# A change to a kernel

A Trainium2 kernel in raw Bass. Each change is traced through the code before it is run; then its result is given, and at the end why.

## The inputs

From the reference program:

~~~python
D_MODEL = 1024
BATCH = 1
SEQ = 512
DEPTH = 1
N_META = 16
ATTN_HEADS = 4
ATTN_HEAD_DIM = 64
ATTN_VALUE_DIM = 2 * ATTN_HEAD_DIM
ATTN_WIDTH = ATTN_HEADS * ATTN_VALUE_DIM
CONV_WIDTH = D_MODEL - ATTN_WIDTH
CONV_K = 3
MIX_WIDTH = ATTN_WIDTH + CONV_WIDTH
IN_PROJ_WIDTH = 3 * ATTN_WIDTH + 3 * CONV_WIDTH
N_EXPERTS = 16
EC_CAPACITY_FACTOR = 2
D_FF_EXPERT = 2 * D_MODEL
ROPE_THETA = 10000.0
Q_BLOCK = 128
NORM_EPS = 1e-6
DEPTH_2 = 2
CHUNK = 64
N_MEM = 256
N_A_LAYERS = DEPTH_2 // 2
N_B_LAYERS = DEPTH_2 - N_A_LAYERS
EPS = 1e-6
M_HEADS = 4
M_HEAD_DIM = D_MODEL // M_HEADS
M_WIDTH = M_HEADS * M_HEAD_DIM
CONV_W = 4
B_HEADS = 8
QK_NOPE = 128
QK_ROPE = 64
QK_HEAD = QK_NOPE + QK_ROPE
V_HEAD = 128
B_WIDTH = B_HEADS * V_HEAD
Q_LORA = 384
KV_LORA = 256
MEM_HEADS = 4
MEM_HEAD_DIM = 128
MEM_WIDTH = MEM_HEADS * MEM_HEAD_DIM
A_IN = 2 * M_WIDTH + 3 * M_WIDTH + 2 * M_HEADS + 2 * MEM_WIDTH
B_IN = Q_LORA + B_WIDTH + 2 * MEM_WIDTH
A_MIX = M_WIDTH + MEM_WIDTH
def setup_inputs(seed=0):
    out = dict(first_inputs(seed))
    for name, value in second_inputs(seed + 1).items():
        if name != "x":
            out[name + "_2"] = value
    return out
def setup_inputs(seed=0):
    import zlib
    import numpy as np
    out = dict(_drawn_inputs(seed))
    spreads = {}
    factors = {'lambda_q1': 8.0,
     'attn_subln_g': 4.578,
     'ffn_norm_g': 4.658,
     'a_norm_2': 6.581,
     'a_conv_b_2': 64.0,
     'a_ig_bias_2': 200.0,
     'a_h_norm_2': 8.0,
     'b_norm_2': 8.0,
     'b_q_lat_norm_2': 8.0,
     'b_q_gain_2': 8.0,
     'kv_norm_2': 8.0,
     'kv_lat_norm_2': 8.0,
     'k_gain_2': 8.0,
     'mem_norm_2': 8.0,
     'mem_q_gain_2': 8.0,
     'mem_k_gain_2': 8.0}
    for name, (base, spread) in spreads.items():
        noise = np.random.default_rng([zlib.crc32(name.encode()), seed]).standard_normal(out[name].shape)
        drawn = base * np.exp(spread * noise) if base else spread * noise
        out[name] = __import__('jax').numpy.asarray(drawn.astype(out[name].dtype))
    for name, factor in factors.items():
        out[name] = (out[name] * factor).astype(out[name].dtype)
    return out
~~~

## The kernel

This version passes the check below. Parts that the changes do not touch are left out, as marked.

~~~python
from contextlib import ExitStack
import numpy as np
import concourse.bass as bass
from concourse import mybir
F32 = mybir.dt.float32
F32R = mybir.dt.float32r
U32 = mybir.dt.uint32
ALU = mybir.AluOpType
ACT = mybir.ActivationFunctionType
AX = mybir.AxisListType
P = 128
D = 1024
KD = D // P
META = 16
SEQ = 512
L1 = META + SEQ
TILES1 = [(i * P, min(P, L1 - i * P)) for i in range(-(-L1 // P))]
TILES2 = [(i * P, P) for i in range(SEQ // P)]
HALF1 = L1 // 2
EPS = 1e-6
LAM_INIT = 0.2
AH, AV = 4, 128
# ... lines 23 to 27 left out
MEM = 256
MH, MDH = 4, 256
MW = MH * MDH
MEMH, MEMD = 4, 128
BH = 8
NOPE, ROPE = 128, 64
# ... lines 34 to 36 left out
SLOT = 2048
# ... lines 38 to 50 left out
    ident = np.eye(P)
# ... lines 52 to 59 left out
    after = (i[:, None] > i[None, :])
# ... lines 61 to 73 left out
        def step(ins):
            self.count += 1
            ins.then_inc(self.sem, 1)
            engine.wait_ge(self.sem, self.count)
# ... lines 78 to 82 left out
        self.ps = ctx.enter_context(nc.psum_tensor("ps", [P, 8, 512], F32))
        self.ring_at = 16640
# ... lines 85 to 93 left out
        self.ident = self.masks[:, 0:P]
        self.rot = self.masks[:, P:2 * P]
        self.upto = self.masks[:, 2 * P:3 * P]
        self.after = self.masks[:, 3 * P:4 * P]
# ... lines 98 to 113 left out
        self.taken = 0
# ... lines 115 to 130 left out
    def at(self, name, shape, offset, dt=F32):
        return self.nc.alloc_sbuf_tensor_at(name, shape, dt, offset=offset)
# ... lines 133 to 137 left out
    def area(self, name, shape, offset, dt=F32):
        assert self.arena + offset + 4 * int(np.prod(shape[1:])) <= 229344, name
        return self.at(name, shape, self.arena + offset, dt)
# ... lines 141 to 180 left out
    def send_experts(self, sp, upto):
        while self.experts_sent < upto:
            n = self.experts_sent
            self.expert_load(sp, 12 + n if n < 8 else n - 8, 0, n % NPIECE)
            self.experts_sent += 1
# ... lines 186 to 194 left out
    nc, ps = m.nc, m.ps
    nt = len(tiles)
    normed = m.at(f"{name}_normed", [P, 2, D], temp)
    junk = m.at(f"{name}_junk", [P, D], temp + 8 * D)
    ss = m.at(f"{name}_ss", [P, 3, nt], temp + 12 * D)
# ... lines 200 to 203 left out
    turned = m.sem(f"{name}_turned")
# ... lines 205 to 263 left out
        self.ready = m.sem(f"{name}_ready")
        self.out = {"act": m.sem(f"{name}_act_took"), "dve": m.sem(f"{name}_dve_took")}
        self.units = []
# ... lines 267 to 279 left out
        pair = 2 * (n % self.pairs)
        ps = self.m.ps
# ... lines 282 to 289 left out
    def products(self, pe, after=None):
# ... lines 291 to 320 left out
    def take(self, which, engine, step):
        for n, (j, u, name, count) in enumerate(self.units):
            if name != which:
                continue
            engine.wait_ge(self.ready, n + 1)
            ins = self.jobs[j]["take"](step, u, self.psum(n))
            if ins is None:
                engine.sem_inc(self.out[which], 1)
            else:
                ins.then_inc(self.out[which], 1)
    def send(self, sp, ahead=2):
        self.m.send_blocks(sp, self.first + len(self.jobs) + ahead)
class SplitGemm:
# ... lines 334 to 342 left out
        self.ready = m.sem(f"{name}_ready")
        self.out = {"act": m.sem(f"{name}_act_took"), "dve": m.sem(f"{name}_dve_took")}
        self.steps, self.units, self.first_unit, self.first_step = [], [], [], []
# ... lines 346 to 371 left out
        bank = self.m.ps[:, n % 8, :]
# ... lines 373 to 392 left out
    def products(self, pe):
        m, s = self.m, 0
        for j, job in enumerate(self.jobs):
# ... lines 396 to 401 left out
            for k in range(k_tiles):
                w, a = self.w_split[s % self.ns], self.a_split[s % self.ns]
                pe.wait_ge(self.low, 2 * s + 2)
                for u in range(n_units):
# ... lines 406 to 408 left out
                    for i, (x, y) in enumerate(((0, 0), (0, 1), (1, 0))):
                        if job["kind"] == "features":
                            lhs, rhs = w[:, x, u * P:(u + 1) * P], a[:, y, 0:tokens]
                        else:
                            t0, rows = job["tiles"][u]
                            lhs, rhs = a[:, x, t0:t0 + rows], w[:, y, 0:cols]
# ... lines 415 to 440 left out
    def take(self, which, engine, n):
        j, u, _, _, done, _ = self.units[n]
        engine.wait_ge(*done)
        ins = self.jobs[j]["take"](None, u, self.psum(n))
        if ins is None:
            engine.sem_inc(self.out[which], 1)
        else:
            ins.then_inc(self.out[which], 1)
    def split(self, which, engine, after=None):
# ... lines 450 to 461 left out
    def send(self, sp, ahead=2):
# ... lines 463 to 479 left out
def setup_stage(m, h, turns, rows, names):
    nc, ps, dram = m.nc, m.ps, m.dram
# ... lines 482 to 487 left out
    turned = m.sem("gains_turned")
    sums = m.sem("lambda_sums_ready")
    exps = m.sem("lambda_exps_ready")
    m.tokens_loaded = m.sem("tokens_loaded")
    m.turns_loaded = m.sem("turns_loaded")
    at, m.col_of, loads = 0, {}, []
# ... lines 494 to 502 left out
    with nc.Block() as block:
        @block.sync
        def _(sp):
# ... lines 506 to 518 left out
            for i, name in enumerate(("a_ig_bias_2", "a_fg_bias_2")):
                sp.dma_start(m.gate_bias[:, MH * i:MH * (i + 1)],
                             dram[name].to_broadcast([P, MH])).then_inc(small, 16)
            sp.dma_start(turns[:], dram["turns"]).then_inc(m.turns_loaded, 16)
            m.send_blocks(sp, 2)
            sp.wait_ge(m.tokens_loaded, 16 * (1 + len(TILES1)))
            sp.wait_ge(m.turns_loaded, 16)
        @block.tensor
        def _(pe):
# ... lines 528 to 530 left out
            ins.then_inc(turned, 1)
        @block.vector
        def _(dve):
# ... lines 534 to 542 left out
            dve.wait_ge(turned, 1)
            step(nc.vector.tensor_copy(m.cols[:], ps[:, 0:2, 0:P]))
            dve.wait_ge(exps, 1)
# ... lines 546 to 548 left out
        def _(act):
            act.wait_ge(sums, 2)
            nc.scalar.activation(ls[:, 2:4], ls[:, 0:2], ACT.Exp).then_inc(exps, 1)
def projection_stage(m, hn, qk, v, raw, turns, rot_work):
    nc, ps = m.nc, m.ps
    halved = lambda t: t.rearrange("p (a b) -> p a b", a=2)
    scale = 64.0 ** -0.5
    def take_qk(block):
        def take(step, u, psum):
            return nc.scalar.activation(halved(qk[:, 4 * block + u, :]), psum, ACT.Copy,
                                        scale=scale if block == 0 else 1.0)
# ... lines 560 to 562 left out
    def take_raw(part):
        def take(step, u, psum):
            return nc.scalar.activation(halved(raw[:, 4 * part + u, :]), psum, ACT.Copy)
        return take
    takes = [("features", take_qk(0)), ("features", take_qk(1)), ("tokens", take_v)] + [
        ("features", take_raw(i)) for i in range(3)]
    jobs = [dict(kind=kind, act=hn, tiles=TILES1, engine="act", take=take) for kind, take in takes]
    g = Gemm(m, "in1", jobs, pairs=3)
    rotated = m.sem("in1_rotated")
    rot_taken = m.sem("in1_rot_taken")
    with nc.Block() as block:
# ... lines 574 to 580 stand in the diff
                pe.wait_ge(g.out["act"], n + 1)
                if n >= 1:
                    pe.wait_ge(rot_taken, n)
                for a in range(2):
                    ins = pe.matmul(ps[:, 6 + a, 0:HALF1], m.rot, qk[:, n, a * HALF1:(a + 1) * HALF1],
# ... lines 586 to 589 left out
        def _(act):
            g.take("act", act, m.act_steps.on(act))
        @block.vector
        def _(dve):
            step = m.dve_steps.on(dve)
            for n in range(8):
                dve.wait_ge(rotated, n + 1)
                nc.vector.tensor_tensor(halved(rot_work[:, n % 2, :]), ps[:, 6:8, 0:HALF1],
                                        halved(turns[:, 1, :]), ALU.mult).then_inc(rot_taken, 1)
                step(nc.vector.tensor_tensor(qk[:, n, :], qk[:, n, :], turns[:, 0, :], ALU.mult))
                dve.wait_ge(rot_taken, n + 1)
                step(nc.vector.tensor_tensor(qk[:, n, :], qk[:, n, :], rot_work[:, n % 2, :], ALU.add))
# ... lines 602 to 614 stand in the diff
    scored = m.sem("da_scored")
    maxed = m.sem("da_maxed")
    q_ready = m.sem("da_q_ready")
    exped = m.sem("da_exped")
    mixed_ready = m.sem("da_weights")
    turned = m.sem("da_turned")
    pt_ready = m.sem("da_pt_ready")
    summed = m.sem("da_summed")
    o_ready = m.sem("da_o_ready")
    squared = m.sem("da_squared")
    root = m.sem("da_root")
    scaled = m.sem("da_scaled")
# ... lines 627 to 633 stand in the diff
            def scores(u):
# ... lines 635 to 669 stand in the diff
                    ins = pe.transpose(ps[:, t % 4, h * P:h * P + n], o[0:n, t, h, :], m.ident[0:n, 0:n])
                ins.then_inc(o_turned, 1)
# ... lines 672 to 674 left out
        def _(dve):
            step = m.dve_steps.on(dve)
            nc.vector.memset(ss[:], 1.0).then_inc(cleared, 1)
            dve.wait_ge(cleared, 1)
# ... lines 679 to 685 stand in the diff
                step(nc.vector.tensor_scalar(e[0:n, b, 1, :], e[0:n, b, 1, :], st[0:n, b, 6:7], None, ALU.mult))
                nc.vector.scalar_tensor_tensor(out=e[0:n, b, 0, :], in0=e[0:n, b, 0, :], scalar=st[0:n, b, 4:5],
                                               in1=e[0:n, b, 1, :], op0=ALU.mult,
                                               op1=ALU.add).then_inc(mixed_ready, 1)
            def squares(u):
                h, t = units[u]
                n = TILES1[t][1]
                dve.wait_ge(o_ready, u + 1)
                nc.vector.tensor_tensor_reduce(
                    out=junk[0:n, :], in0=o[0:n, t, h, :], in1=o[0:n, t, h, :], scale=1.0 / AV, scalar=0.0,
# ... lines 696 to 712 stand in the diff
                nc.vector.tensor_tensor(o[0:n, t], o[0:n, t], spread(ss[0:n, 2, t * AH:(t + 1) * AH], AV),
                                        ALU.mult).then_inc(scaled, 1)
            for t, (t0, n) in enumerate(TILES1):
                dve.wait_ge(o_turned, t + 1)
# ... lines 717 to 747 stand in the diff
        def _(pool):
            step = m.pool_steps.on(pool)
            g = nc.gpsimd
            g.memset(qz[:], 0.0).then_inc(q_ready, 1)
            pool.wait_ge(q_ready, 1)
            def queries(u):
                h, t = units[u]
                t0, n = TILES1[t]
                if u >= 3:
                    pool.wait_ge(scored, 2 * (u - 2))
                for i in range(2):
                    d = slice(64 * i, 64 * i + 64)
                    g.tensor_copy(qz[d, u % 3, i, 0:n], qk[d, h, t0:t0 + n]).then_inc(q_ready, 1)
# ... lines 761 to 778 left out
def out_stage(m, name, mixed, x, tiles, slots, ahead=2):
    def take(c):
        def f(step, u, psum):
            to = x[0:tiles[u][1], u, c * 512:(c + 1) * 512]
            return m.nc.vector.tensor_tensor(to, psum, to, ALU.add)
        return f
    SplitGemm(m, name, [dict(kind="tokens", act=mixed, tiles=tiles, engine="dve", take=take(c))
                        for c in range(2)], slots).stage(ahead)
def router_stage(m, hn, at):
    nc, ps = m.nc, m.ps
    nt = len(TILES1)
    w = m.area("router_w", [P, KD, NE], at)
    aff = m.area("router_aff", [P, nt, NE], at + 512)
    st = m.area("router_st", [P, 3, 8], at + 832)
# ... lines 793 to 799 left out
    exped = m.sem("router_exped")
    normed = m.sem("router_normed")
    turned = m.sem("router_turned")
    picked = m.sem("router_picked")
    picks_turned = m.sem("router_picks_turned")
    with nc.Block() as block:
# ... lines 806 to 810 left out
        def _(pe):
# ... lines 812 to 821 left out
            ins.then_inc(turned, 1)
            pe.wait_ge(picked, 1)
            pe.transpose(ps[0:CAP, 0, 0:NE], vals[:, 0:CAP], m.ident[0:NE, 0:NE])
            pe.transpose(ps[0:CAP, 0, NE:2 * NE], idxf[:, 0:CAP], m.ident[0:NE, 0:NE]).then_inc(picks_turned, 1)
        @block.vector
        def _(dve):
# ... lines 828 to 833 left out
            nc.vector.tensor_tensor(aff[:], aff[:], spread(st[:, 0, 0:nt], NE), ALU.subtract).then_inc(shifted, 1)
            dve.wait_ge(exped, 1)
            step(nc.vector.tensor_reduce(st[:, 1, 0:nt], aff[:], AX.X, ALU.add))
            step(nc.vector.reciprocal(st[:, 2, 0:nt], st[:, 1, 0:nt]))
            nc.vector.tensor_tensor(aff[:], aff[:], spread(st[:, 2, 0:nt], NE), ALU.mult).then_inc(normed, 1)
            dve.wait_ge(turned, 1)
# ... lines 840 to 853 left out
        def _(act):
            act.wait_ge(shifted, 1)
            nc.scalar.activation(aff[:], aff[:], ACT.Exp).then_inc(exped, 1)
def experts_stage(m, at):
    nc, ps = m.nc, m.ps
# ... lines 859 to 878 left out
    turned = m.sem("ex_hidden_turned")
# ... lines 880 to 932 left out
            def turn(unit):
                for k in range(KD):
                    ins = pe.transpose(ps[:, 6 + k // 4, (k % 4) * CAP:(k % 4 + 1) * CAP],
                                       hid[:, k * P:(k + 1) * P], m.ident[0:CAP, 0:CAP])
                ins.then_inc(turned, 1)
# ... lines 938 to 983 left out
            def take_turned(unit):
                act.wait_ge(turned, unit + 1)
                nc.scalar.activation(h_part[0][:].rearrange("p (a k) c -> p a (k c)", a=2),
                                     ps[:, 6:8, 0:4 * CAP], ACT.Copy).then_inc(h_high, 1)
# ... lines 988 to 1105 left out
def final_norm_stage(m, x, at):
    nc = m.nc
    grow = m.area("fin_gain", [P, D], at)
    junk = m.area("fin_junk", [P, D], at + 4096)
    ss = m.area("fin_ss", [P, 3, 4], at + 8192)
# ... lines 1111 to 1114 left out
    with nc.Block() as block:
# ... lines 1116 to 1122 left out
        def _(dve):
            step = m.dve_steps.on(dve)
            for t in range(4):
                dve.wait_ge(loaded[t], 16)
                nc.vector.tensor_tensor_reduce(
                    out=junk[:], in0=x[:, t, :], in1=x[:, t, :], scale=1.0 / D, scalar=0.0,
                    op0=ALU.mult, op1=ALU.add, accum_out=ss[:, 0, t:t + 1]).then_inc(squared, 1)
# ... lines 1130 to 1137 left out
        def _(act):
            act.wait_ge(squared, 4)
            nc.scalar.activation(ss[:, 1, :], ss[:, 0, :], ACT.Sqrt, bias=m.eps[:, 0:1]).then_inc(root, 1)
def group_norm_stage(m, name, jobs, at):
    nc, ps = m.nc, m.ps
    n_ss = sum(j["src"].shape[1] * j["src"].shape[2] for j in jobs)
    ss = m.area(f"{name}_ss", [P, 3, n_ss], at)
    junk = m.area(f"{name}_junk", [P, 512], at + -(-12 * n_ss // 32) * 32)
# ... lines 1146 to 1148 left out
    turned = m.sem(f"{name}_turned")
    taken = m.sem(f"{name}_taken")
    work, c = [], 0
    for j in jobs:
        _, nt, g, width = j["src"].shape
# ... lines 1154 to 1156 left out
    with nc.Block() as block:
        @block.vector
        def _(dve):
# ... lines 1160 to 1166 left out
            nc.vector.tensor_copy(ss[:, 2, :], ss[:, 0, :]).then_inc(squared, 1)
            dve.wait_ge(root, 1)
            step(nc.vector.reciprocal(ss[:, 2, :], ss[:, 1, :]))
            for j, t, g, width, c in work:
                x = j["src"][:, t]
                nc.vector.tensor_tensor(x, x, spread(ss[:, 2, c:c + g], width), ALU.mult).then_inc(scaled, 1)
            for n, (j, t, g, width, c) in enumerate(work):
                dve.wait_ge(turned, n + 1)
# ... lines 1175 to 1180 left out
                ins.then_inc(taken, 1)
        @block.scalar
        def _(act):
            act.wait_ge(squared, 1)
            nc.scalar.activation(ss[:, 1, :], ss[:, 0, :], ACT.Sqrt, bias=m.eps[:, 0:1]).then_inc(root, 1)
        @block.tensor
        def _(pe):
            for n, (j, t, g, width, c) in enumerate(work):
                pe.wait_ge(scaled, n + 1)
                if n >= 8:
                    pe.wait_ge(taken, n - 7)
                x = j["src"][:, t].rearrange("p g w -> p (g w)")
                for i in range(g * width // P):
                    ins = pe.transpose(ps[:, n % 8, i * P:(i + 1) * P], x[:, i * P:(i + 1) * P], m.ident)
# ... lines 1195 to 1203 stand in the diff
    ready = m.sem(f"{name}_ready")
    turned = m.sem(f"{name}_turned")
    pt_ready = m.sem(f"{name}_pt_ready")
    summed = m.sem(f"{name}_summed")
    taken = m.sem(f"{name}_taken")
    nu = len(units)
    with nc.Block() as block:
# ... lines 1211 to 1220 stand in the diff
                pe.wait_ge(ready, u + 1)
# ... lines 1222 to 1228 stand in the diff
                pe.wait_ge(pt_ready, u + 1)
                if u >= 2:
# ... lines 1231 to 1289 stand in the diff
                 values=[mv[:, s, h * P:(h + 1) * P] for s in range(MEM // P)],
                 y=y[:, 8 + h, t * P:(t + 1) * P])
            for h in range(MEMH) for t in range(4)]
def memory_stage(m, mem_t, mk_tok, mvs, slots):
    nc = m.nc
    tiles = [(0, P), (P, P)]
    def take(dst):
        def f(step, u, psum):
            return nc.scalar.activation(dst[:, u, :], psum, ACT.Copy)
        return f
# ... lines 1300 to 1302 left out
def mlstm_in_stage(m, hn, qk, v, y, mq, gates, at):
# ... lines 1304 to 1316 left out
    def finish(n):
        act.wait_ge(conv_done, n + 1)
        act.activation(qk[:, n, :], acc[:, n % 2, :], ACT.Silu,
                       bias=m.col("a_conv_b", n)).then_inc(silu_done, 1)
    def take_qk(block):
        def f(step, u, psum):
# ... lines 1323 to 1327 left out
            act.activation(raw[:, n % 3, 3:], psum, ACT.Copy).then_inc(raw_ready, 1)
# ... lines 1329 to 1356 left out
    takes = {"qk": ("features", take_qk), "v": ("tokens", take_v), "o": ("features", take_o),
# ... lines 1358 to 1400 left out
            g.split("dve", dve, after)
def mlstm_stage(m, qk, v, gates, ht, y, at):
    nc, ps = m.nc, m.ps
# ... lines 1404 to 1419 stand in the diff
    ln_ready = m.sem("xl_ln")
    lf_ready = m.sem("xl_lf")
# ... lines 1422 to 1425 left out
    maxed = m.sem("xl_maxed")
    exped = m.sem("xl_exped")
    p_ready = m.sem("xl_p_ready")
    den_ready = m.sem("xl_den_ready")
    turned = m.sem("xl_turned")
    pt_ready = m.sem("xl_pt_ready")
    summed = m.sem("xl_summed")
    h_ready = m.sem("xl_h_ready")
# ... lines 1434 to 1438 left out
    nu = len(units)
    QS = MDH ** -0.5
    with nc.Block() as block:
# ... lines 1442 to 1445 left out
        def _(pe):
# ... lines 1447 to 1452 left out
            def scores(u):
                h, t = units[u]
                w = (t + 1) * P
                if u >= 2:
                    pe.wait_ge(p_ready, u - 1)
                pe.wait_ge(b_ready, h + 1)
                for i in range(t, -1, -1):
                    ins = pe.matmul(ps[:, u % 2, 0:(i + 1) * P], m.upto if i == t else m.ones,
                                    b[:, i, 0:(i + 1) * P], start=(i == t), stop=(i == 0))
                ins.then_inc(decayed, 1)
                for k in range(2):
                    ins = pe.matmul(ps[:, 2 + u % 2, 0:w], qk[:, 2 * h + k, t * P:(t + 1) * P],
                                    qk[:, 8 + 2 * h + k, 0:w], start=(k == 0), stop=(k == 1))
                ins.then_inc(scored, 1)
# ... lines 1467 to 1476 stand in the diff
                pe.wait_ge(pt_ready, u + 1)
                if u == 0:
                    pe.wait_ge(b_ready, 1)
                if u >= 2:
                    pe.wait_ge(h_ready, u - 1)
                for s in range(t + 1):
# ... lines 1483 to 1495 stand in the diff
                    pe.wait_ge(y_taken, f - 3)
                for t in range(4):
                    ins = pe.transpose(ps[:, f % 4, t * P:(t + 1) * P], ht[:, t, f * P:(f + 1) * P], m.ident)
                ins.then_inc(h_turned, 1)
        @block.vector
        def _(dve):
            step = m.dve_steps.on(dve)
            gb = lambda k: m.gate_bias[:, MH * k:MH * (k + 1)].unsqueeze(1).to_broadcast([P, 4, MH])
            flat = lambda x: x.rearrange("p a b -> p (a b)")
            step(nc.vector.tensor_tensor(ig[:], gates[:, :, 0:MH], gb(0), ALU.add))
# ... lines 1506 to 1518 left out
            def build(h):
                if h:
                    dve.wait_ge(decayed, 4 * h)
                for u in range(4):
# ... lines 1523 to 1527 left out
                    ins = nc.vector.scalar_tensor_tensor(out=b[:, u, c], in0=m.ident, scalar=ig[:, u, h:h + 1],
                                                         in1=b[:, u, c], op0=ALU.mult, op1=ALU.add)
                ins.then_inc(b_ready, 1)
            def head(u):
                h, t = units[u]
                w = (t + 1) * P
# ... lines 1534 to 1551 stand in the diff
                step(nc.vector.tensor_scalar(s[:, 4:5], s[:, 3:4], -1.0, None, ALU.mult))
                step(nc.vector.tensor_tensor(s[:, 4:5], s[:, 4:5], s[:, 3:4], ALU.max))
                step(nc.vector.tensor_tensor(s[:, 4:5], s[:, 4:5], s[:, 2:3], ALU.max))
                nc.vector.reciprocal(s[:, 5:6], s[:, 4:5]).then_inc(den_ready, 1)
            def squares(u):
                h, t = units[u]
                dve.wait_ge(h_ready, u + 1)
                x = ht[:, t, h * MDH:(h + 1) * MDH]
                nc.vector.tensor_tensor_reduce(
                    out=junk[:], in0=x, in1=x, scale=1.0 / MDH, scalar=0.0, op0=ALU.mult, op1=ALU.add,
# ... lines 1562 to 1576 stand in the diff
                x = ht[:, t, :].rearrange("p (h w) -> p h w", h=MH)
                nc.vector.tensor_tensor(x, x, spread(ss[:, 2, t * MH:(t + 1) * MH], MDH),
# ... lines 1579 to 1584 left out
        def _(act):
            act.wait_ge(abs_ready, 1)
            nc.scalar.activation(tmp[:, 1, :], tmp[:, 0, :], ACT.Exp, scale=-1.0).then_inc(exp_ready, 1)
            act.wait_ge(one_ready, 1)
            nc.scalar.activation(tmp[:, 0, :], tmp[:, 1, :], ACT.Ln).then_inc(ln_ready, 1)
            def exps(u):
                h, t = units[u]
                w = (t + 1) * P
# ... lines 1593 to 1617 stand in the diff
    g = Gemm(m, name, jobs)
    with m.nc.Block() as block:
# ... lines 1620 to 1628 left out
def rotary_stage(m, turn, at):
# ... lines 1630 to 1637 left out
    with nc.Block() as block:
# ... lines 1639 to 1661 left out
        def _(act):
            act.wait_ge(reduced, 1)
            nc.scalar.activation(turn[:, 0], ang[:], ACT.Sin, scale=0.5)
            nc.scalar.activation(turn[:, 1], ang[:], ACT.Sin).then_inc(sines, 1)
def finish_stage(m, name, nope, pe_part, gpe, gain, factor, turn, nope_t, pe_t, at, x_at, padded=False):
    nc, ps = m.nc, m.ps
    junk = m.area(f"{name}_junk", [P, BH, NOPE], at)
    x = m.at(f"{name}_pe", [P, 2, BH, ROPE], x_at)
    w = m.area(f"{name}_work", [P, BH, ROPE], at + 4096)
    ss = m.area(f"{name}_ss", [P, 4, 4, BH], at + 6144)
# ... lines 1672 to 1674 left out
    ready = m.sem(f"{name}_ready")
    turned = m.sem(f"{name}_turned")
    taken = m.sem(f"{name}_taken")
    with nc.Block() as block:
        @block.vector
        def _(dve):
# ... lines 1681 to 1690 left out
            ts(ss[:, 0], ss[:, 0], 1.0 / QKH, None, ALU.mult).then_inc(squared, 1)
# ... lines 1692 to 1694 left out
            for t in range(4):
                r = ss[:, 2, t, :]
                if t >= 2:
                    dve.wait_ge(turned, t - 1)
# ... lines 1699 to 1711 left out
                tt(o[:, :, 32:64], o[:, :, 32:64], j, ALU.add).then_inc(ready, 1)
                dve.wait_ge(ready, t + 1)
        @block.scalar
        def _(act):
            act.wait_ge(squared, 1)
            nc.scalar.activation(ss[:, 1], ss[:, 0], ACT.Sqrt, bias=m.eps[:, 0:1]).then_inc(root, 1)
            for t in range(4):
                c = slice(t * P, (t + 1) * P)
                b = 4 * (t % 2)
                act.wait_ge(turned, t + 1)
                for half in range(2):
                    nc.scalar.activation(nope_t[:, 4 * half:4 * half + 4, c],
                                         ps[:, b + half, :].rearrange("p (k c) -> p k c", k=4), ACT.Copy,
                                         scale=m.col(gain))
# ... lines 1726 to 1734 left out
                ins.then_inc(taken, 1)
        @block.tensor
        def _(pe):
            for t in range(4):
                b = 4 * (t % 2)
                pe.wait_ge(ready, t + 1)
                if t >= 2:
                    pe.wait_ge(taken, t - 1)
# ... lines 1743 to 1747 left out
                ins.then_inc(turned, 1)
def two_blocks(nc, dram):
    with ExitStack() as ctx:
# ... lines 1751 to 1766 left out
        for _, _, start, width in MLSTM_IN:
# ... lines 1768 to 1801 left out
        at = 20480 + 2 * feat + 10240
# ... lines 1803 to 1814 left out
        spare = [m.arena + 20480 + feat + 8320 * i for i in range(3)]
        out_stage(m, "out1", hn, h, TILES1, spare, ahead=0)
        m.close()
        def store_tokens(sp, normed, ready, stored):
            for t, (t0, n) in enumerate(TILES1):
                sp.dma_start(m.resid[t0:t0 + n, :], h[0:n, t, :]).then_inc(m.resid_stored, 16)
            for t, (t0, n) in enumerate(TILES1):
                sp.wait_ge(ready, t + 1)
                sp.dma_start(m.xhat[t0:t0 + n, :], normed[0:n, t % 2, :]).then_inc(stored[t % 2], 16)
            sp.wait_ge(m.resid_stored, 16 * len(TILES1))
            for i in range(2):
                sp.wait_ge(stored[i], 16 * len(range(i, len(TILES1), 2)))
# ... lines 1827 to 1886 left out
        turn = m.area("turn3", [P, 2, 4, 32], 106496)
# ... lines 1888 to 1903 left out
        def take_kv(c):
            def f(step, u, psum):
                act = m.nc.scalar
                pair = psum.rearrange("p (h w) -> p h w", h=2)
# ... lines 1908 to 1944 left out
        finish_stage(m, "fq", lambda t: q_of(t)[:, :, 0:NOPE], lambda t: q_of(t)[:, :, NOPE:], m.gpe[:, 0, :],
                     "q_nope", QKH ** -0.5, turn, qt, qpt, 98304, m.low_ring + 12288, padded=True)
        m.close()
        units = []
        for hd in range(BH):
            for t in range(4):
                c, w = slice(t * P, (t + 1) * P), (t + 1) * P
# ... lines 1952 to 1958 stand in the diff
        result_stage(m, x)
        m.close()
# ... lines 1961 to 1997 left out
~~~

## The check

Each version is built for the chip and then run in the instruction-level simulator with its race detector on. The run must end, and the outputs must be finite and agree with the reference within bounds. A version can fail by a data race, a semaphore race, a deadlock, NaN or inf, wrong values, a read of memory that it has not written, or a refusal by the build. The simulator fills memory that was never written with NaN and refuses most reads of bytes that still belong to an earlier tile.

## Change 1, to the kernel above

~~~diff
--- before.py
+++ after.py
@@ -574,7 +574,7 @@
         @block.sync
         def _(sp):
             g.send(sp)
-            m.send_experts(sp, 4)
+            m.send_experts(sp, 3)
         @block.tensor
         def _(pe):
             def rotate(n):
@@ -602,13 +602,14 @@
 def diff_attention_stage(m, qk, v, raw, mixed, at):
     nc, ps = m.nc, m.ps
     units = [(h, t) for h in range(AH) for t in range(len(TILES1))]
-    e = m.area("da_e", [P, 2, 2, L1], at)
-    pt = m.area("da_pt", [P, 2, len(TILES1), P], at + 16 * L1)
-    at += 16 * L1 + 8 * len(TILES1) * P
-    st = m.area("da_st", [P, 2, 8], at)
-    ss = m.area("da_ss", [P, 3, len(TILES1) * AH], at + 64)
-    qz = m.area("da_qz", [P, 3, 2, P], at + 64 + 256)
-    spare = m.ring_at + 10 * SLOT * 4
+    e = m.area("da_e", [P, 3, 2, L1], at)
+    at += 24 * L1
+    st = m.area("da_st", [P, 3, 8], at)
+    ss = m.area("da_ss", [P, 3, len(TILES1) * AH], at + 96)
+    qz = m.area("da_qz", [P, 3, 2, P], at + 96 + 256)
+    spare = m.ring_at + 9 * SLOT * 4
+    pt = m.at("da_pt", [P, 2, len(TILES1), P], spare)
+    spare += 8 * len(TILES1) * P
     o = m.at("da_o", [P, len(TILES1), AH, AV], spare)
     cw = m.at("da_conv", [P, 2, L1], spare + 4 * len(TILES1) * AH * AV)
     junk = m.at("da_junk", [P, AV], spare + 4 * len(TILES1) * AH * AV + 8 * L1)
@@ -627,7 +628,11 @@
     o_turned = m.sem("da_o_turned")
     cleared = m.sem("da_cleared")
     mixed_taken = m.sem("da_mixed_taken")
-    nt = len(TILES1)
+    nt, nu = len(TILES1), len(units)
+    def pair(u, i):
+        return (0, 2, 6)[(2 * u + i) % 3]
+    def out_of(u):
+        return slice((1 + u % 2) * P, (1 + u % 2) * P + AV)
     with nc.Block() as block:
         @block.tensor
         def _(pe):
@@ -635,35 +640,39 @@
                 h, t = units[u]
                 t0, n = TILES1[t]
                 pe.wait_ge(q_ready, 2 * u + 3)
-                if u >= 1:
-                    pe.wait_ge(exped, 2 * u)
                 for i in range(2):
+                    if 2 * u + i >= 3:
+                        pe.wait_ge(exped, 2 * u + i - 2)
                     for a in range(2):
-                        ins = pe.matmul(ps[0:n, 2 * i + a, 0:HALF1], qz[:, u % 3, i, 0:n],
+                        ins = pe.matmul(ps[0:n, pair(u, i) + a, 0:HALF1], qz[:, u % 3, i, 0:n],
                                         qk[:, 4 + h, a * HALF1:(a + 1) * HALF1], start=True, stop=True)
                     ins.then_inc(scored, 1)
-            def values(u):
-                h, t = units[u]
-                n = TILES1[t][1]
+            def turn(u):
+                n = TILES1[units[u][1]][1]
                 pe.wait_ge(mixed_ready, u + 1)
                 if u >= 1:
                     pe.wait_ge(pt_ready, u)
                 for s, (s0, w) in enumerate(TILES1):
                     ins = pe.transpose(ps[0:w, 4 + s // 4, (s % 4) * P:(s % 4) * P + n],
-                                       e[0:n, u % 2, 0, s0:s0 + w], m.ident[0:n, 0:n])
+                                       e[0:n, u % 3, 0, s0:s0 + w], m.ident[0:n, 0:n])
                 ins.then_inc(turned, 1)
+            def values(u):
+                h, t = units[u]
+                n = TILES1[t][1]
                 pe.wait_ge(pt_ready, u + 1)
                 if u >= 2:
                     pe.wait_ge(o_ready, u - 1)
                 for s, (s0, w) in enumerate(TILES1):
-                    ins = pe.matmul(ps[0:n, 6 + u % 2, 0:AV], pt[0:w, u % 2, s, 0:n],
+                    ins = pe.matmul(ps[0:n, 5, out_of(u)], pt[0:w, u % 2, s, 0:n],
                                     v[0:w, s, h * AV:(h + 1) * AV], start=(s == 0), stop=(s == nt - 1))
                 ins.then_inc(summed, 1)
-            for u in range(len(units)):
-                scores(u)
-                if u >= 1:
-                    values(u - 1)
-            values(len(units) - 1)
+            for u in range(nu + 3):
+                if u < nu:
+                    scores(u)
+                if 2 <= u < nu + 2:
+                    turn(u - 2)
+                if u >= 3:
+                    values(u - 3)
             for t, (_, n) in enumerate(TILES1):
                 pe.wait_ge(scaled, t + 1)
                 for h in range(AH):
@@ -679,7 +688,7 @@
             step(nc.vector.tensor_scalar(m.col("subln"), m.col("subln"), 1.0 - LAM_INIT, None, ALU.mult))
             def combine(u):
                 n = TILES1[units[u][1]][1]
-                b = u % 2
+                b = u % 3
                 dve.wait_ge(exped, 2 * u + 2)
                 step(nc.vector.reciprocal(st[0:n, b, 4:6], st[0:n, b, 2:4]))
                 step(nc.vector.tensor_tensor(st[0:n, b, 6:7], st[0:n, b, 5:6], m.lam[0:n, :], ALU.mult))
@@ -696,17 +705,19 @@
                     op0=ALU.mult, op1=ALU.add,
                     accum_out=ss[0:n, 0, t * AH + h:t * AH + h + 1]).then_inc(squared, 1)
                 dve.wait_ge(squared, u + 1)
-            for u, (h, t) in enumerate(units):
-                n = TILES1[t][1]
+            def maxima(u):
+                n = TILES1[units[u][1]][1]
                 for i in range(2):
                     dve.wait_ge(scored, 2 * u + i + 1)
-                    nc.vector.tensor_reduce(st[0:n, u % 2, i:i + 1], ps[0:n, 2 * i:2 * i + 2, 0:HALF1],
+                    nc.vector.tensor_reduce(st[0:n, u % 3, i:i + 1], ps[0:n, pair(u, i):pair(u, i) + 2, 0:HALF1],
                                             AX.XY, ALU.max, negate=True).then_inc(maxed, 1)
-                combine(u)
-                if u >= 2:
-                    squares(u - 2)
-            for u in (len(units) - 2, len(units) - 1):
-                squares(u)
+            for u in range(nu + 4):
+                if u < nu:
+                    maxima(u)
+                if 1 <= u <= nu:
+                    combine(u - 1)
+                if u >= 4:
+                    squares(u - 4)
             dve.wait_ge(root, 1)
             step(nc.vector.reciprocal(ss[:, 2, :], ss[:, 1, :]))
             for t, (_, n) in enumerate(TILES1):
@@ -717,31 +728,39 @@
                 bank = ps[:, t % 4, :].rearrange("p (k c) -> p k c", k=4)[:, :, 0:n]
                 nc.vector.tensor_scalar(mixed[:, 0:AH, t0:t0 + n], bank, m.col("subln"), None,
                                         ALU.mult).then_inc(mixed_taken, 1)
-        def after_unit(act, u):
-            h, t = units[u]
-            n = TILES1[t][1]
+        def take_turned(act, u):
+            n = TILES1[units[u][1]][1]
             w = TILES1[-1][1]
             act.wait_ge(turned, u + 1)
+            if u >= 2:
+                act.wait_ge(summed, u - 1)
             nc.scalar.activation(pt[:, u % 2, 0:4, 0:n], ps[:, 4, :].rearrange("p (k c) -> p k c", k=4)[:, :, 0:n],
                                  ACT.Copy)
             nc.scalar.activation(pt[0:w, u % 2, 4, 0:n], ps[0:w, 5, 0:n], ACT.Copy).then_inc(pt_ready, 1)
+        def take_values(act, u):
+            h, t = units[u]
+            n = TILES1[t][1]
             act.wait_ge(summed, u + 1)
-            nc.scalar.activation(o[0:n, t, h, :], ps[0:n, 6 + u % 2, 0:AV], ACT.Copy).then_inc(o_ready, 1)
+            nc.scalar.activation(o[0:n, t, h, :], ps[0:n, 5, out_of(u)], ACT.Copy).then_inc(o_ready, 1)
         @block.scalar
         def _(act):
-            for u, (h, t) in enumerate(units):
-                n = TILES1[t][1]
-                b = u % 2
+            def exps(u):
+                n = TILES1[units[u][1]][1]
+                b = u % 3
                 for i in range(2):
                     act.wait_ge(maxed, 2 * u + i + 1)
-                    if u >= 2:
-                        act.wait_ge(turned, u - 1)
+                    if u >= 3:
+                        act.wait_ge(turned, u - 2)
                     nc.scalar.activation(e[0:n, b, i, :].rearrange("p (a c) -> p a c", a=2),
-                                         ps[0:n, 2 * i:2 * i + 2, 0:HALF1], ACT.Exp, bias=st[0:n, b, i:i + 1],
+                                         ps[0:n, pair(u, i):pair(u, i) + 2, 0:HALF1], ACT.Exp, bias=st[0:n, b, i:i + 1],
                                          accum_out=st[0:n, b, 2 + i:3 + i]).then_inc(exped, 1)
-                if u >= 1:
-                    after_unit(act, u - 1)
-            after_unit(act, len(units) - 1)
+            for u in range(nu + 3):
+                if u < nu:
+                    exps(u)
+                if 2 <= u < nu + 2:
+                    take_turned(act, u - 2)
+                if u >= 3:
+                    take_values(act, u - 3)
             act.wait_ge(squared, len(units))
             nc.scalar.activation(ss[:, 1, :], ss[:, 0, :], ACT.Sqrt, bias=m.eps[:, 0:1]).then_inc(root, 1)
         @block.gpsimd
@@ -1195,9 +1214,9 @@
                 ins.then_inc(turned, 1)
 def attention_stage(m, name, units, at):
     nc, ps = m.nc, m.ps
-    probs = m.area(f"{name}_probs", [P, 3, 512], at)
-    pt = m.area(f"{name}_pt", [P, 2, 512], at + 6144)
-    st = m.area(f"{name}_st", [P, 3, 4], at + 10240)
+    probs = m.area(f"{name}_probs", [P, 4, 512], at)
+    pt = m.area(f"{name}_pt", [P, 2, 512], at + 8192)
+    st = m.area(f"{name}_st", [P, 4, 4], at + 12288)
     scored = m.sem(f"{name}_scored")
     maxed = m.sem(f"{name}_maxed")
     exped = m.sem(f"{name}_exped")
@@ -1211,10 +1230,10 @@
         @block.tensor
         def _(pe):
             def scores(u):
-                if u >= 2:
-                    pe.wait_ge(exped, u - 1)
+                if u >= 3:
+                    pe.wait_ge(exped, u - 2)
                 for i, (lhs, rhs) in enumerate(units[u]["scores"]):
-                    ins = pe.matmul(ps[:, u % 2, 0:units[u]["width"]], lhs, rhs,
+                    ins = pe.matmul(ps[:, u % 3, 0:units[u]["width"]], lhs, rhs,
                                     start=(i == 0), stop=(i == len(units[u]["scores"]) - 1))
                 ins.then_inc(scored, 1)
             def turn(u):
@@ -1222,7 +1241,7 @@
                 if u >= 2:
                     pe.wait_ge(pt_ready, u - 1)
                 for s in range(units[u]["width"] // P):
-                    ins = pe.transpose(ps[:, 2 + u % 2, s * P:(s + 1) * P], probs[:, u % 3, s * P:(s + 1) * P],
+                    ins = pe.transpose(ps[:, 3 + u % 2, s * P:(s + 1) * P], probs[:, u % 4, s * P:(s + 1) * P],
                                        m.ident)
                 ins.then_inc(turned, 1)
             def values(u):
@@ -1231,59 +1250,59 @@
                     pe.wait_ge(taken, u - 1)
                 vs = units[u]["values"]
                 for s, v in enumerate(vs):
-                    ins = pe.matmul(ps[:, 4 + u % 2, 0:P], v, pt[:, u % 2, s * P:(s + 1) * P],
+                    ins = pe.matmul(ps[:, 5 + u % 2, 0:P], v, pt[:, u % 2, s * P:(s + 1) * P],
                                     start=(s == 0), stop=(s == len(vs) - 1))
                 ins.then_inc(summed, 1)
-            for u in range(nu + 2):
+            for u in range(nu + 3):
                 if u < nu:
                     scores(u)
-                if 1 <= u <= nu:
-                    turn(u - 1)
-                if u >= 2:
-                    values(u - 2)
+                if 2 <= u < nu + 2:
+                    turn(u - 2)
+                if u >= 3:
+                    values(u - 3)
         @block.vector
         def _(dve):
             step = m.dve_steps.on(dve)
             def head(u):
                 w = units[u]["width"]
                 dve.wait_ge(scored, u + 1)
-                s = ps[:, u % 2, 0:w]
+                s = ps[:, u % 3, 0:w]
                 if units[u]["mask"] is not None:
                     step(nc.vector.tensor_tensor(s[:, w - P:w], s[:, w - P:w], units[u]["mask"], ALU.add))
-                nc.vector.tensor_reduce(st[:, u % 3, 0:1], s, AX.X, ALU.max, negate=True).then_inc(maxed, 1)
+                nc.vector.tensor_reduce(st[:, u % 4, 0:1], s, AX.X, ALU.max, negate=True).then_inc(maxed, 1)
             def norm(u):
                 w = units[u]["width"]
                 dve.wait_ge(exped, u + 1)
-                step(nc.vector.reciprocal(st[:, u % 3, 2:3], st[:, u % 3, 1:2]))
-                p = probs[:, u % 3, 0:w]
-                nc.vector.tensor_scalar(p, p, st[:, u % 3, 2:3], None, ALU.mult).then_inc(ready, 1)
+                step(nc.vector.reciprocal(st[:, u % 4, 2:3], st[:, u % 4, 1:2]))
+                p = probs[:, u % 4, 0:w]
+                nc.vector.tensor_scalar(p, p, st[:, u % 4, 2:3], None, ALU.mult).then_inc(ready, 1)
             def take(u):
                 dve.wait_ge(summed, u + 1)
                 y = units[u]["y"]
-                nc.vector.tensor_tensor(y, ps[:, 4 + u % 2, 0:P], y, ALU.mult).then_inc(taken, 1)
-            for u in range(nu + 3):
+                nc.vector.tensor_tensor(y, ps[:, 5 + u % 2, 0:P], y, ALU.mult).then_inc(taken, 1)
+            for u in range(nu + 4):
                 if u < nu:
                     head(u)
                 if 1 <= u <= nu:
                     norm(u - 1)
-                if u >= 3:
-                    take(u - 3)
+                if u >= 4:
+                    take(u - 4)
         @block.scalar
         def _(act):
-            for u in range(nu + 1):
+            for u in range(nu + 2):
                 if u < nu:
                     w = units[u]["width"]
                     act.wait_ge(maxed, u + 1)
-                    if u >= 3:
-                        act.wait_ge(turned, u - 2)
-                    nc.scalar.activation(probs[:, u % 3, 0:w], ps[:, u % 2, 0:w], ACT.Exp,
-                                         bias=st[:, u % 3, 0:1], accum_out=st[:, u % 3, 1:2]).then_inc(exped, 1)
-                if u >= 1:
-                    w = units[u - 1]["width"]
-                    act.wait_ge(turned, u)
-                    if u >= 3:
-                        act.wait_ge(summed, u - 2)
-                    nc.scalar.activation(pt[:, (u - 1) % 2, 0:w], ps[:, 2 + (u - 1) % 2, 0:w],
+                    if u >= 4:
+                        act.wait_ge(turned, u - 3)
+                    nc.scalar.activation(probs[:, u % 4, 0:w], ps[:, u % 3, 0:w], ACT.Exp,
+                                         bias=st[:, u % 4, 0:1], accum_out=st[:, u % 4, 1:2]).then_inc(exped, 1)
+                if u >= 2:
+                    w = units[u - 2]["width"]
+                    act.wait_ge(turned, u - 1)
+                    if u >= 4:
+                        act.wait_ge(summed, u - 3)
+                    nc.scalar.activation(pt[:, u % 2, 0:w], ps[:, 3 + u % 2, 0:w],
                                          ACT.Copy).then_inc(pt_ready, 1)
 def memory_units(mq, mk, mv, y):
     return [dict(scores=[(mq[:, h, t * P:(t + 1) * P], mk[:, h, :])], width=MEM, mask=None,
@@ -1404,16 +1423,16 @@
     units = [(h, t) for h in range(MH) for t in range(4)]
     b = m.area("xl_b", [P, 4, SEQ], at)
     e = m.area("xl_e", [P, 2, SEQ], at + 8192)
-    p = m.area("xl_p", [P, 2, SEQ], at + 12288)
-    pt = m.area("xl_pt", [P, 2, SEQ], at + 16384)
-    at += 20480
+    p = m.area("xl_p", [P, 3, SEQ], at + 12288)
+    pt = m.area("xl_pt", [P, 2, SEQ], at + 18432)
+    at += 22528
     lf = m.area("xl_lf", [P, 4, MH], at)
     ig = m.area("xl_ig", [P, 4, MH], at + 64)
     tmp = m.area("xl_tmp", [P, 2, 4 * MH], at + 128)
     nb = m.area("xl_nb", [P, 4, MH], at + 256)
-    st = m.area("xl_st", [P, 3, 8], at + 320)
-    ss = m.area("xl_ss", [P, 3, 4 * MH], at + 416)
-    junk = m.area("xl_junk", [P, MDH], at + 608)
+    st = m.area("xl_st", [P, 6, 8], at + 320)
+    ss = m.area("xl_ss", [P, 3, 4 * MH], at + 512)
+    junk = m.area("xl_junk", [P, MDH], at + 704)
     abs_ready = m.sem("xl_abs")
     exp_ready = m.sem("xl_exp")
     one_ready = m.sem("xl_one")
@@ -1467,10 +1486,10 @@
             def turn(u):
                 t = units[u][1]
                 pe.wait_ge(p_ready, u + 1)
-                if u >= 1:
-                    pe.wait_ge(pt_ready, u)
+                if u >= 2:
+                    pe.wait_ge(pt_ready, u - 1)
                 for s in range(t + 1):
-                    ins = pe.transpose(ps[:, 4, s * P:(s + 1) * P], p[:, u % 2, s * P:(s + 1) * P], m.ident)
+                    ins = pe.transpose(ps[:, 4 + u % 2, s * P:(s + 1) * P], p[:, u % 3, s * P:(s + 1) * P], m.ident)
                 ins.then_inc(turned, 1)
             def values(u):
                 h, t = units[u]
@@ -1483,13 +1502,13 @@
                     ins = pe.matmul(ps[:, 6 + u % 2, 0:MDH], pt[:, u % 2, s * P:(s + 1) * P],
                                     v[:, s, h * MDH:(h + 1) * MDH], start=(s == 0), stop=(s == t))
                 ins.then_inc(summed, 1)
-            for u in range(nu):
-                scores(u)
-                if u >= 1:
-                    turn(u - 1)
-                    values(u - 1)
-            turn(nu - 1)
-            values(nu - 1)
+            for u in range(nu + 3):
+                if u < nu:
+                    scores(u)
+                if 2 <= u < nu + 2:
+                    turn(u - 2)
+                if u >= 3:
+                    values(u - 3)
             pe.wait_ge(scaled, 4)
             for f in range(MW // P):
                 if f >= 4:
@@ -1534,18 +1553,18 @@
                 x = ps[:, u % 2, 0:w]
                 dve.wait_ge(decayed, u + 1)
                 step(nc.vector.tensor_tensor(x[:, t * P:w], x[:, t * P:w], m.causal, ALU.add))
-                step(nc.vector.tensor_reduce(st[:, u % 3, 0:1], x, AX.X, ALU.max, negate=True))
-                nc.vector.tensor_tensor(st[:, u % 3, 1:2], st[:, u % 3, 0:1], nb[:, t, h:h + 1],
+                step(nc.vector.tensor_reduce(st[:, u % 6, 0:1], x, AX.X, ALU.max, negate=True))
+                nc.vector.tensor_tensor(st[:, u % 6, 1:2], st[:, u % 6, 0:1], nb[:, t, h:h + 1],
                                         ALU.min).then_inc(maxed, 1)
             def weigh(u):
                 h, t = units[u]
                 w = (t + 1) * P
-                s = st[:, u % 3, :]
+                s = st[:, u % 6, :]
                 dve.wait_ge(exped, u + 1)
                 dve.wait_ge(scored, u + 1)
-                if u >= 2:
-                    dve.wait_ge(turned, u - 1)
-                nc.vector.scalar_tensor_tensor(out=p[:, u % 2, 0:w], in0=ps[:, 2 + u % 2, 0:w], scalar=QS,
+                if u >= 3:
+                    dve.wait_ge(turned, u - 2)
+                nc.vector.scalar_tensor_tensor(out=p[:, u % 3, 0:w], in0=ps[:, 2 + u % 2, 0:w], scalar=QS,
                                                in1=e[:, u % 2, 0:w], op0=ALU.mult, op1=ALU.mult,
                                                accum_out=s[:, 3:4]).then_inc(p_ready, 1)
                 dve.wait_ge(p_ready, u + 1)
@@ -1562,15 +1581,15 @@
                     accum_out=ss[:, 0, t * MH + h:t * MH + h + 1]).then_inc(squared, 1)
                 dve.wait_ge(squared, u + 1)
             build(0)
-            for u in range(nu):
-                head(u)
+            for u in range(nu + 4):
+                if u < nu:
+                    head(u)
                 if u % 4 == 3 and u + 1 < nu:
                     build((u + 1) // 4)
-                weigh(u)
-                if u >= 2:
-                    squares(u - 2)
-            squares(nu - 2)
-            squares(nu - 1)
+                if 1 <= u <= nu:
+                    weigh(u - 1)
+                if u >= 4:
+                    squares(u - 4)
             dve.wait_ge(root, 1)
             step(nc.vector.reciprocal(ss[:, 2, :], ss[:, 1, :]))
             for t in range(4):
@@ -1593,25 +1612,28 @@
                 act.wait_ge(maxed, u + 1)
                 if u >= 2:
                     act.wait_ge(p_ready, u - 1)
-                if u >= 3:
-                    act.wait_ge(den_ready, u - 2)
-                nc.scalar.activation(st[:, u % 3, 2:3], st[:, u % 3, 1:2], ACT.Exp)
+                nc.scalar.activation(st[:, u % 6, 2:3], st[:, u % 6, 1:2], ACT.Exp)
                 nc.scalar.activation(e[:, u % 2, 0:w], ps[:, u % 2, 0:w], ACT.Exp,
-                                     bias=st[:, u % 3, 1:2]).then_inc(exped, 1)
-            def takes(u):
+                                     bias=st[:, u % 6, 1:2]).then_inc(exped, 1)
+            def take_turned(u):
+                w = (units[u][1] + 1) * P
+                act.wait_ge(turned, u + 1)
+                if u >= 2:
+                    act.wait_ge(summed, u - 1)
+                nc.scalar.activation(pt[:, u % 2, 0:w], ps[:, 4 + u % 2, 0:w], ACT.Copy).then_inc(pt_ready, 1)
+            def take_values(u):
                 h, t = units[u]
-                w = (t + 1) * P
-                act.wait_ge(turned, u + 1)
-                nc.scalar.activation(pt[:, u % 2, 0:w], ps[:, 4, 0:w], ACT.Copy).then_inc(pt_ready, 1)
                 act.wait_ge(summed, u + 1)
                 act.wait_ge(den_ready, u + 1)
                 nc.scalar.activation(ht[:, t, h * MDH:(h + 1) * MDH], ps[:, 6 + u % 2, 0:MDH], ACT.Copy,
-                                     scale=st[:, u % 3, 5:6]).then_inc(h_ready, 1)
-            for u in range(nu):
-                exps(u)
-                if u >= 1:
-                    takes(u - 1)
-            takes(nu - 1)
+                                     scale=st[:, u % 6, 5:6]).then_inc(h_ready, 1)
+            for u in range(nu + 3):
+                if u < nu:
+                    exps(u)
+                if 2 <= u < nu + 2:
+                    take_turned(u - 2)
+                if u >= 3:
+                    take_values(u - 3)
             act.wait_ge(squared, nu)
             nc.scalar.activation(ss[:, 1, :], ss[:, 0, :], ACT.Sqrt, bias=m.eps[:, 0:1]).then_inc(root, 1)
 def copy_stage(m, name, jobs):
@@ -1952,7 +1974,7 @@
                 units.append(dict(scores=[(qt[:, hd, c], kt[:, hd, 0:w]), (qpt[:, hd, c], kpt[:, hd // 2, 0:w])],
                                   width=w, mask=m.chunk, values=[v[:, s, hd, :] for s in range(t + 1)],
                                   y=y[:, hd, c]))
-        attention_stage(m, "ba", units, 98304)
+        attention_stage(m, "ba", units, 16384)
         m.close()
         out_stage(m, "out3", y, x, TILES2, work_slots, ahead=0)
         m.close()
~~~

### Trace

1. Hunks in order.
- `projection_stage`: `send_experts(sp, 4)` becomes 3.
- `diff_attention_stage`: `e` and `st` get 3 slots, `pt` moves to ring slot 9. Scores rotate over bank pairs `(0, 2, 6)`. Value sums move from banks 6/7 into bank 5 at columns `out_of(u)`. `turn` is split from `values`; PE, DVE and ACT loops get new lags.
- `attention_stage`: `probs` and `st` get 4 slots, scores use banks 0-2, transposes 3-4, values 5-6, new lags.
- `mlstm_stage`: `p` gets 3 slots, `st` 6, transposes use banks 4/5, the `den_ready` wait in `exps` is removed, new lags.
- `two_blocks`: the "ba" work area moves from 98304 to 16384.

2. Space in the differential attention. Old arena use: 16·528 + 8·5·128 + 64 + 256 + 3072 = 16960 bytes. New: 24·528 + 96 + 256 + 3072 = 16096, smaller. `ss` takes 3·20·4 = 240 of its 256 bytes. In the ring, from `ring_at + 9*8192`: `pt` 5120, `o` 10240, `cw` 4224, `junk` 512, total 20096, ending inside slot 11, below slot 12 (24576). The offsets do not overlap each other. Which experts and blocks occupy slot 9 is decided in lines left out.

3. Score banks. Score k = 2u+i goes to pair `(0, 2, 6)[k % 3]`: k=0 banks 0-1, k=1 banks 2-3, k=2 banks 6-7, k=3 banks 0-1 again. The writer of k waits `exped >= k - 2`, which means exp k-3 finished; that exp waited `maxed` of k-3, so both readers of the pair are done. DVE max and ACT exp of one k are ordered by `maxed`. For k=39 the wait is 37 of 40. Closed by `pe.wait_ge(exped, 2 * u + i - 2)`.

4. Does the new order deadlock? PE trip u: scores(u), turn(u-2), values(u-3). ACT trip u: exps(u), take_turned(u-2), take_values(u-3). DVE trip u: maxima(u), combine(u-1), squares(u-4). scores(u) needs exps up to (u-1, 0), from ACT trip u-1. turn(u-2) needs combine(u-2), DVE trip u-1, and `pt_ready >= u-2`, take_turned(u-3), ACT trip u-1. values(u-3) needs the same and `o_ready >= u-4`, ACT trip u-2. exps(u) needs `turned >= u-2`, PE trip u-1. Each wait points to an earlier trip or an earlier place in the same trip, so no cycle forms here.

5. `e` and `st` slots. exps(u) overwrites `e[u % 3]` after `turned >= u - 2`, so turn(u-3) has read it, and that turn waited combine(u-3). maxima(u) writes `st[u % 3, i]`, last read as bias by exps(u-3); DVE passed `exped >= 2u-2` in combine(u-2) one trip earlier. These slots are safe.

6. Bank 5 now has two uses. The fifth key tile (s=4, 16 rows) is transposed into `ps[0:16, 5, 0:n]`, columns 0-127. Values go to `ps[0:n, 5, out_of(u)]`, columns 128-255 for even u and 256-383 for odd u, on partitions 0..n-1. All of these fall in the quadrant of partitions 0-31 of bank 5, in whole or in part. The Trainium skill, "PSUM — Partial Sum Buffer", states that two engines on the same bank and quadrant at once collide even when their columns are disjoint, and that guarding goes by bank and quadrant, not by address. The question is whether every PE write to bank 5 is ordered against every ACT read of it.

7. Run by hand.
- PE trip 2: turn(0), `turned` = 1. ACT trip 2: take_turned(0), `pt_ready` = 1.
- PE trip 3: turn(1) waits `pt_ready >= 1`, writes bank 5 columns 0-127, `turned` = 2. Then values(0) waits only `pe.wait_ge(pt_ready, u + 1)` = 1, already met, and issues five matmuls into `ps[0:128, 5, 128:256]`.
- ACT trip 3: take_turned(1) waits `turned >= 2`; the `summed` wait is skipped for u < 2. Its second copy reads `ps[0:w, 5, 0:n]`.
Nothing orders values(0) against this read: ACT does not wait for `summed >= 1` until take_values(0), after the copy, and PE does not wait for `pt_ready >= 2` until trip 4.

8. A middle trip. take_turned(10) waits `summed >= 9`, values(8), while the neighbour on PE after turn(10) is values(9), which waits `pt_ready >= 10` and `o_ready >= 8`. The pair values(9) and take_turned(10) is unordered in the same way. A second pair: turn(11) waits `pt_ready >= 11`, raised by take_turned(10), and ACT's next instruction, take_values(9), reads bank 5 columns 256-383 while turn(11) may write columns 0-127; turn has no `o_ready` wait. values(10) waits `o_ready >= 9`, take_values(8) only. On the last trip values(19) waits `pt_ready >= 20` and `o_ready >= 18`, leaving take_values(18) unordered with it. These are PSUM bank conflicts between TensorE writes and ScalarE reads on every unit. In the old code values went to banks 6/7, and bank 5 was guarded by `turned` and `pt_ready` alone.

9. Written-bits in bank 5. Each values group is issued whole, start to stop, with no transpose between its matmuls, and the Trainium skill's PSUM page says matmuls complete in program order and that a first matmul clears bits, not data. The sums themselves are sound; the fault is only the concurrency.

10. `attention_stage`. scores(u) into bank `u % 3` waits `exped >= u - 2`. ACT trip u copies unit u-2 with `pt[u % 2]` and bank `3 + u % 2`, and u % 2 equals (u-2) % 2. It waits `turned >= u - 1` and `summed >= u - 3`, values(u-4), the last reader of that `pt` slot. `probs[u % 4]` is guarded by `turned >= u - 3`. values(u) waits `taken >= u - 1`, take(u-2) at DVE trip u+2, before PE trip u+3. Banks 0-6 each have a single role. The area grows from 10288 to 12352 bytes; what lies at 16384 for "ba" is in lines left out.

11. `mlstm_stage`. `p` 6144 bytes from 12288 ends at 18432, `pt` ends at 22528, `st` takes 192 bytes from 320 to 512. With build(1) now before weigh(2) in DVE trip 3: it needs `decayed >= 4`, scores(3), which needs `p_ready >= 2`, weigh(1) from trip 2, so it proceeds. The removed `den_ready` wait: exps(u) writes `st[u % 6, 2]`, and ACT passed `den_ready >= u - 3` in take_values(u-4), covering weigh(u-6). head(u) reuses the slot read by take_values(u-6); squares(u-5) waited `h_ready >= u - 4`. Banks 4/5 are guarded by `pt_ready >= u - 1`, `pt` by `summed >= u - 1`. No fault appears in the printed lines.

12. Weighing. The first attention stage runs before the others, and its bank 5 carries unordered PE writes and ACT reads from values(0) against take_turned(1) onward, on every schedule. The moves into ring slot 9 and offset 16384 rest on unseen lines and are not counted. The forecast is a failure by a PSUM bank conflict in `diff_attention_stage`.

Verdict before the run: it fails with a data race (chance of passing: 14 in 100).

### Result

The version failed with a data race.

~~~text
PsumBankConflict: PSUM bank conflict (core 0): Activation READ(ps) and the earlier PE WRITE(ps) both use PSUM bank 5, partitions 0-31, and nothing orders them: the earlier instruction is PE instruction #448 and engine Activation is only synchronized with PE instructions through #444.
Prior Instruction I-903 :  PE Matmult out=[dt.float32@ps_set+2688:[[4096, 128], [1, 128]]] in=[dt.float32@v1_64_set+1536:[[2560, 128], [1, 128]], dt.float32@da_pt_854_set+384:[[1280, 128], [1, 128]]] start_tensor_calc=False stop_tensor_calc=False tile_size=(128, 128) tile_position=(0, 0) 
Current Instruction I-1650 : ACT Activation out=[dt.float32@da_pt_854_set+1152:[[1280, 16], [1, 128]]] in=[dt.float32@ps_set+2560:[[4096, 16], [1, 128]], 0, 1, 0] func=ActivationFunctionType.Copy  update:S[da_pt_ready]++1
~~~

## Trying a fix

Step 7 found this: PE #448 is values(0), s=3, at 2688 (bank 5, column 128); Activation reads 2560 into `da_pt` slot 1, synchronized through #444, the end of turn(1). Step 8 names the sibling pairs. Bank 5 needs strict alternation of PE writes and Activation reads.

~~~diff
--- before.py
+++ after.py
@@ -653,4 +653,6 @@
                 if u >= 1:
                     pe.wait_ge(pt_ready, u)
+                if u >= 2:
+                    pe.wait_ge(o_ready, u - 1)
                 for s, (s0, w) in enumerate(TILES1):
                     ins = pe.transpose(ps[0:w, 4 + s // 4, (s % 4) * P:(s % 4) * P + n],
@@ -660,7 +662,7 @@
                 h, t = units[u]
                 n = TILES1[t][1]
-                pe.wait_ge(pt_ready, u + 1)
-                if u >= 2:
-                    pe.wait_ge(o_ready, u - 1)
+                pe.wait_ge(pt_ready, min(u + 2, nu))
+                if u >= 1:
+                    pe.wait_ge(o_ready, u)
                 for s, (s0, w) in enumerate(TILES1):
                     ins = pe.matmul(ps[0:n, 5, out_of(u)], pt[0:w, u % 2, s, 0:n],
~~~

values(u) now follows take_turned(u+1) and take_values(u-1); turn(u) follows take_values(u-2). With `turned` and `summed` on the other side, every bank 5 access pair is ordered. Each new wait points to an earlier trip or to take_turned of the same trip, whose turn PE has already issued, and `min` covers the last unit, so no deadlock is expected. The remaining risk is space: ring slot 9, offset 16384 and the larger attention areas rest on left-out lines. Chance of passing: 80 in 100.

The patched version passed the check.

The pass bears out that bank 5 was the fault; the patched version was not run on a chip. The patch cures it: TensorE writes and ScalarE accesses of bank 5 now alternate. It gives up `values(u)` beside `take_turned(u + 1)`. Only the fifth transpose of `turn` uses bank 5, so holding the four into bank 4 for `o_ready` is more order than that bank needs. The hunks outside this stage passed along with it, none tested alone.

## Why change 1 failed

The deciding rule is in the Trainium skill, "PSUM — Partial Sum Buffer": two engines on one bank and quadrant at once collide even at disjoint columns. Before the change, values used `6 + u % 2`, so `turned` with `pt_ready` alone was enough for bank 5.

On a chip (not run), the same page gives status 1004 and mostly wrong reads whenever the accesses overlap.

The trace in hindsight. Step 7 decided it, on the rule in step 6. Steps 2 and 10 left ring slot 9 and offset 16384 to left-out lines. The patched version keeps both, along with the `attention_stage` and `mlstm_stage` edits of steps 10 and 11, and the check passes with them. The message names one conflict, so the further pairs of step 8 were not shown by the run; the patched version orders them too.

To carry over. When a pipelining change packs a second use into a PSUM bank, even at other columns, check that any two accesses of that bank and quadrant by different engines among TensorE, ScalarE and VectorE are ordered, including those of the neighbouring unit under the new lags.
